# A change to a kernel

A Trainium2 kernel in raw Bass. Each change is traced through the code before it is run; then its result is given, and at the end why.

## The inputs

From the reference program:

~~~python
D_MODEL = 1024
BATCH = 1
SEQ = 256
DEPTH = 2
N_A_LAYERS = DEPTH // 2
N_B_LAYERS = DEPTH - N_A_LAYERS
A_CHUNK = 128
A_GROUPS = 8
A_WIDTH = 2 * D_MODEL
A_GROUP_DIM = A_WIDTH // A_GROUPS
B_HEADS = 16
B_HEAD_DIM = D_MODEL // B_HEADS
B_BLOCK = 256
B_TOPK = 3
B_QCHUNK = 32
N_EXPERTS = 64
TOP_K = 8
N_GROUPS = 8
TOPK_GROUPS = 4
EXPERT_DIM = 256
SHARED_DIM = 256
ROUTED_SCALE = 2.5
MOE_ROW_BLOCK = 128
RMS_EPS = 1e-6
LN_EPS = 1e-5
NEG_INF = -1e30
POOL_GROUPS = 4
POOL_GROUP_DIM = 128
POOL_WIDTH = POOL_GROUPS * POOL_GROUP_DIM
POOL_WINDOWS = (2, 4, 8, 16)
LRU_HEADS = 10
LRU_HEAD_DIM = 128
LRU_WIDTH = LRU_HEADS * LRU_HEAD_DIM
CONV_WIDTH = 4
LRU_C = 8.0
D_FF = 2816
EPS = 1e-6
IN_WIDTH = POOL_WIDTH + 2 * LRU_WIDTH + 2 * D_MODEL
_drawn_inputs = setup_inputs
def setup_inputs(seed=0):
    out = dict(first_inputs(seed))
    for name, value in second_inputs(seed + 1).items():
        if name != "x":
            out[name + "_2"] = value
    return out
def setup_inputs(seed=0):
    import zlib
    import numpy as np
    out = dict(_drawn_inputs(seed))
    spreads = {}
    factors = {'norm_mix': 8.0,
     'norm_ffn': 2.809,
     'a_b_in': 8.0,
     'a_ln_g': 8.0,
     'a_ln_b': 8.0,
     'a_b_s': 8.0,
     'kv_norm': 8.0,
     'kv_ada_b': 8.0,
     'norm_ffn1_2': 4.689,
     'norm_mix_2': 3.841,
     'pool_b_2': 54.765,
     'conv_b_2': 3.251,
     'lru_b_a_2': 48.228,
     'lru_b_x_2': 24.067,
     'norm_ffn2_2': 5.632,
     'final_norm_2': 8.777}
    for name, (base, spread) in spreads.items():
        noise = np.random.default_rng([zlib.crc32(name.encode()), seed]).standard_normal(out[name].shape)
        drawn = base * np.exp(spread * noise) if base else spread * noise
        out[name] = __import__('jax').numpy.asarray(drawn.astype(out[name].dtype))
    for name, factor in factors.items():
        out[name] = (out[name] * factor).astype(out[name].dtype)
    return out
~~~

## The kernel

This version passes the check below. Parts that the changes do not touch are left out, as marked.

~~~python
from contextlib import ExitStack
import concourse.bass as bass
from concourse import mybir
from concourse.alu_op_type import AluOpType as ALU
ACT = mybir.ActivationFunctionType
AX = mybir.AxisListType
F32 = mybir.dt.float32
F32R = mybir.dt.float32r
BF16 = mybir.dt.bfloat16
I32 = mybir.dt.int32
D = 1024
S = 256
NE = 64
RMS_EPS = 1e-6
LN_EPS = 1e-5
NLOW = 7
NMID = 9
NX = 15
NH = 5
# ... lines 20 to 26 stand in the diff
class Mark:
    def __init__(self, sem, value):
        self.sem = sem
        self.value = value
def flat(marks):
    out = []
    for m in marks:
        if isinstance(m, Mark):
            out.append(m)
        elif m is not None:
            out += flat(m)
    return out
class Queue:
# ... lines 40 to 44 left out
    def do(self, build, *after, tell=True):
        top = {}
        for m in flat(after):
            if self.seen.get(m.sem.name, 0) < m.value:
                self.seen[m.sem.name] = m.value
                top[m.sem.name] = m
        self.ops.append(("op", list(top.values()), build, self.sem if tell else None))
        if tell:
            self.told += 1
            return Mark(self.sem, self.told)
        return None
# ... lines 56 to 58 left out
    def blk(self, build, *waits, tell=None, note=False):
        self.ops.append(("op", list(waits), build, self.sem if note else tell))
        if note:
            self.told += 1
            return Mark(self.sem, self.told)
        return None
# ... lines 65 to 85 left out
    def add(self, name, value=1):
# ... lines 87 to 126 left out
def program(nc, I, out, upto=None, start=None):
# ... lines 128 to 130 left out
def _program(nc, ctx, I, out, upto, start):
# ... lines 132 to 140 left out
    X = sb("x", [128, 8, S])
# ... lines 142 to 146 left out
    WT = nc.alloc_sbuf_tensor_at("b_wt", [128, NH * 2048 + 4096], F32, offset=at_wr)
# ... lines 148 to 155 left out
    R = sb("r", [128, S])
# ... lines 157 to 165 left out
    ONE = sb("one", [128, 128])
    MB = sb("mb", [128, 128], BF16)
# ... lines 168 to 173 left out
    ZR = sb("zr", [128, 1])
# ... lines 175 to 178 left out
    AC = sb("ac", [128, 8, 8])
    SM = sb("sm", [128, 64])
    KC = sb("kc", [128, 160])
    PS = ctx.enter_context(nc.psum_tensor("psum", [128, 8, 512], F32))
    def bank(b):
        return PS[:, b, :]
    def f32(ap):
        return ap.bitcast(F32)
    def mm(o, l, r, start, stop, *after, tell=False):
        return pe.do(lambda e: e.matmul(o, l, r, start=start, stop=stop, skip_group_check=True),
                     *after, tell=tell)
    def transpose(o, i, *after, tell=False, start=True):
        k = i.shape[0]
        return pe.do(lambda e: e.matmul(o, i, IDN[0:k, 0:k], start=start, stop=True, is_transpose=True,
                                        skip_group_check=True), *after, tell=tell)
    def a_fn(o, i, fn, *after, bias=0.0, scale=1.0, accum=None):
        return act.do(lambda e: e.activation(o, i, fn, bias=bias, scale=scale, accum_out=accum)
                      if accum is not None else e.activation(o, i, fn, bias=bias, scale=scale), *after)
    def v_tt(o, a, b, op, *after):
        return dve.do(lambda e: e.tensor_tensor(o, a, b, op), *after)
# ... lines 199 to 202 left out
    def v_stt(o, a, s, b, op0, op1, *after):
        return dve.do(lambda e: e.scalar_tensor_tensor(o, a, s, b, op0, op1), *after)
    def v_cs(o, a, b, init, *after):
        return dve.do(lambda e: e.tensor_tensor_scan(o, a, b, init, ALU.mult, ALU.add), *after)
    def v_cp(o, a, *after):
        return dve.do(lambda e: e.tensor_copy(o, a), *after)
    bank_free = [[] for _ in range(8)]
# ... lines 210 to 253 left out
    k_one = dve.do(lambda e: e.memset(ONE[:], 1.0))
# ... lines 255 to 277 left out
    bank_free[7] = [m]
# ... lines 279 to 285 left out
        bank_free[b] = [c]
# ... lines 287 to 292 left out
    def ada_src(w, c, j):
        return ("raw", w[128 * j:128 * (j + 1), 2048 * c:2048 * (c + 1)].unsqueeze(1), 1)
    class Tile:
        pass
    class Stream:
        def __init__(self):
# ... lines 299 to 303 left out
            self.hfree = [[] for _ in range(NH)]
# ... lines 305 to 313 left out
        def load(self):
            while len(self.tiles) < len(plan):
# ... lines 316 to 326 left out
                if kind == "router":
                    self.expert, self.turn = 0, TURN[pos // 3]
                    kind = "raw"
                old = self.last.get(pos)
# ... lines 331 to 347 left out
                t.here = sp.dma(self.sems[pos], self.count[pos], t.ring.rearrange("p (j f) -> p j f", j=j), src,
                                self.freed.get(old), gate)
# ... lines 350 to 354 left out
        def split(self):
            end = self.halves + self.burst
            while self.at < len(self.tiles) and self.at <= self.taken + self.look and self.halves < end:
# ... lines 358 to 362 left out
                if self.hfree[s] is None:
# ... lines 364 to 367 left out
                mh = a_fn(h, src, ACT.Copy, t.here, self.hfree[s])
                q = pool if k in self.relieve else dve
                ml = q.do((lambda l, src, h: lambda e: e.tensor_tensor(l, src, f32(h), ALU.subtract))(l, src, h),
                          mh, t.here)
                self.hfree[s] = None
# ... lines 373 to 378 left out
        def lend(self, *halves):
            for i in halves:
                self.high[i], self.hfree[i] = self.hfree[i], None
# ... lines 382 to 389 left out
        def done_half(self, t, k, mark):
            self.hfree[t.h[k][4]] = [mark]
        def done_raw(self, t, mark):
            self.freed[t.n] = [mark]
            self.load()
    W = Stream()
    def up(t, b, ready, tokens=False, hs=None, halves=(0, 1)):
        o = bank(b)
        xh, xl = hs or (HH, HL)
        for k in halves:
# ... lines 400 to 403 left out
            for w3, mw, rs in ((h3, mh, (xh, xl)), (l3, ml, (xh,))):
                for j in range(4):
                    for c in range(2):
                        for r in rs:
# ... lines 408 to 411 left out
                            m = mm(o[:, 256 * c:256 * (c + 1)], a, x, first, end and k == 1, mw,
# ... lines 413 to 416 left out
    def down(t, banks, uh, ul, ready, first, last):
# ... lines 418 to 422 left out
        def product(c, part, start, stop, tell):
            w, mw, u, k = part
            b = banks[c // 2]
            return mm(bank(b)[:, 256 * (c % 2):256 * (c % 2) + 256], w[:, 128 * c:128 * (c + 1)],
                      u[:, 256 * k:256 * (k + 1)], start and c % 2 == 0, stop, mw, ready,
                      bank_free[b] if start and c % 2 == 0 else None, tell=tell)
        if last:
            for c in range(8):
                for i, part in enumerate(parts[0] + parts[1]):
# ... lines 432 to 437 left out
        for k in range(2):
            for n in (2, 1):
                for c in range(8):
                    for i, part in enumerate(parts[k][0:2] if n == 2 else parts[k][2:3]):
# ... lines 442 to 444 left out
    ufree = [[] for _ in range(NA)]
    ucount = [0]
    def u_slot():
        s = ucount[0] % NA
        ucount[0] += 1
        return s, UH[:, s, :], UL[:, s, :]
    RC = SM[:, 8:10]
    sa_free = [[k_mb], [k_mb]]
    st = {"x": [[] for _ in range(8)], "xr": [[] for _ in range(8)], "acc_free": [], "r_free": []}
    sq_free = [[], []]
    hfree = [[]]
    def two(ap):
        return ap.unsqueeze(1).to_broadcast([128, 2, S])
    def pair(ap):
        return ap.rearrange("p (a s) -> p a s", a=2)
    def table(fn):
        a_fn(SM[:, 10:11], ONE[:, 0:1], fn, k_one)
    def squares(c):
        q = c % 2
        a = a_fn(SQ[:, q, :], X[:, c, :], ACT.Square, st["x"][c], sq_free[q])
        st["xr"][c] = st["xr"][c] + [a]
        if c == 0:
            st["acc"] = a
            return
        first = SQ[:, 0, :] if c == 1 else ACC[:]
        m = pool.do(lambda e: e.tensor_tensor(ACC[:], first, SQ[:, q, :], ALU.add), a, st["acc"],
                    st["acc_free"])
        sq_free[q] = [m]
        if c == 1:
            sq_free[0] = [m]
        st["acc"] = m
    def squares_fast(c):
        if c == 0:
# ... lines 478 to 480 left out
        a = a_fn(o, X[:, c, :], ACT.Square, st["x"][c],
                 sq_free[c % 2] if c > 1 else sa_free[1] if c else st["acc_free"])
        st["xr"][c] = st["xr"][c] + [a]
# ... lines 484 to 492 left out
        if c == 7:
            st["acc"] = v_tt(sums[0], sums[0], sums[1], ALU.add, st["sq"][6], st["sq"][7])
            sa_free[1] = [st["acc"]]
    def rstd_rows(b):
        for t in range(2):
            m = mm(bank(b)[:, t:t + 1], ACC[:, 128 * t:128 * (t + 1)], ONE[:, 0:1], t == 0, True, st["acc"],
                   bank_free[b], k_one, tell=True)
        v = v_ts(RC, bank(b)[:, 0:2], 1.0 / D, RMS_EPS, ALU.mult, ALU.add, m, st.get("rc_free"))
        bank_free[b] = [v]
        st["acc_free"] = [m]
        v = dve.do(lambda e: e.reciprocal(RC, RC), v)
        st["rc"] = a_fn(RC, RC, ACT.Sqrt, v)
        st["rc_free"] = []
    def rstd(b):
        rstd_rows(b)
        rstd_spread(b)
    def rstd_spread(b):
        d = [v_t1(DG[:, t, :], IDN[:], RC[:, t:t + 1], ALU.mult, st["rc"], st.get("dg_free"), k_idn)
             for t in range(2)]
        for t in range(2):
            m = mm(bank(b)[:, 128 * t:128 * (t + 1)], ONE[:], DG[:, t, :], t == 0, True, d[t],
                   bank_free[b] if t == 0 else None, k_one, tell=True)
        st["dg_free"] = [m]
        sq_free[0] = sq_free[0] + [m]
        st["rc_free"] = st["rc_free"] + [d[1]]
        st["r"] = v_cp(R[:], bank(b)[:, 0:256], m, st["r_free"])
        bank_free[b] = [st["r"]]
        st["r_free"] = []
    def plain(gain, ready):
        out = []
        for c in range(8 + 2):
            if c < 8:
                st["res"](c)
                h = a_fn(HH[:, c, :], X[:, c, :], ACT.Copy, st["x"][c], hfree[0], ready, scale=gain[:, c:c + 1])
                squares(c)
                out.append([h])
            if c >= 2:
                k = c - 2
                l = v_stt(HL[:, k, :], X[:, k, :], gain[:, k:k + 1], f32(HH[:, k, :]), ALU.mult, ALU.subtract,
                          out[k][0], hfree[0], ready)
                out[k].append(l)
                st["xr"][k] = st["xr"][k] + out[k]
        return out
    def modulated(a_cols, b_cols, ready, hs=None, free=None, low=(dve, dve)):
        xh, xl = hs or (HH, HL)
        free = free if hs else hfree[0]
# ... lines 539 to 541 left out
        for c in range(8 + 3):
            if c < 8:
                v = v_tt(w(c), X[:, c, :], R[:], ALU.mult, st["x"][c], st["r"], out[c - 4] if c > 3 else sa_free)
                st["xr"][c] = st["xr"][c] + [v]
                out.append([v])
            k = c - 1
            if 0 <= k < 8:
# ... lines 549 to 553 left out
                out[k] = [a_fn(xh[:, k, :], w(k), ACT.Copy, v2, free), v2]
            k = c - 3
            if 0 <= k < 8:
                l = low[k % 2].do((lambda k: lambda e: e.tensor_tensor(xl[:, k, :], w(k), f32(xh[:, k, :]),
                                                                       ALU.subtract))(k), out[k], free)
                out[k] = [out[k][0], l]
        st["r_free"] = st["r_free"] + [v]
        sa_free[0] = sa_free[1] = flat(out[4:])
        return out
    def split_u(s, src, uh, ul, *after, scale=None):
        if scale is None:
            h = a_fn(uh, src, ACT.Copy, after, ufree[s])
            l = v_tt(ul, src, f32(uh), ALU.subtract, h, ufree[s])
        else:
            h = a_fn(uh, src, ACT.Copy, after, ufree[s], scale=scale)
            l = v_stt(ul, src, scale, f32(uh), ALU.mult, ALU.subtract, h, ufree[s])
        return [h, l]
    def residual(marks, base, factor, ready):
        def f(c):
            b = base + c // 2
            k = factor if isinstance(factor, float) else factor[:, c:c + 1]
            x = X[:, c, :]
            m = v_stt(x, bank(b)[:, 256 * (c % 2):256 * (c % 2) + 256], k, x, ALU.mult, ALU.add,
                      marks[c], st["x"][c], st["xr"][c], ready)
            if c % 2:
                bank_free[b] = [m]
            st["x"][c], st["xr"][c] = [m], []
# ... lines 581 to 586 left out
    class Ada:
# ... lines 588 to 590 left out
        def step(self):
# ... lines 592 to 596 left out
            for g in range(4):
                m = mm(bank(2)[32 * g:32 * (g + 1), :], SREP[:, j, :], t.ring[:, 512 * g:512 * (g + 1)],
                       j == 0, j == 7, t.here, k_sc, bank_free[2] if j == 0 else None, tell=g == 3)
            W.done_raw(t, m)
            if j == 7:
                r = v_cp(ROW, bank(2), m, row_free[0])
                bank_free[2] = [r]
                def rest():
                    for i in range(4):
                        m = mm(bank(3)[:, 4 * i:4 * i + 4], ROW[:, 128 * i:128 * (i + 1)], PICK[:], i == 0, True,
# ... lines 607 to 610 left out
    def to_cols(m, half, o, bias, norm=None, extra=None):
        src = bank(3)[:, 0:16].rearrange("p (i g) -> p g i", i=4)[:, 2 * half:2 * half + 2, :]
        v = v_tt(o.rearrange("p (g i) -> p g i", g=2), src, bias.rearrange("p (g i) -> p g i", g=2), ALU.add, m,
                 extra, col_m)
        bank_free[3] = [v]
        return v if norm is None else v_stt(o, o, 1.0, norm, ALU.add, ALU.mult, v, col_m)
    A1, B1, A2, B2, A3, B3, G1, G2 = [AC[:, i, :] for i in range(8)]
    ac = {}
    def ada_b(i, k):
        return cols("ada_b", 48 * i + 8 * k, 8)
    def then_mix(i):
        def f(m):
            ac["b1"] = to_cols(m, 0, B1, ada_b(i, 0), extra=ac.get("read1"))
            ac["a1"] = to_cols(m, 1, A1, ada_b(i, 1), cols("norm_mix", 8 * i, 8), extra=ac.get("read1"))
        return f
    def then_g1(i):
        def f(m):
            ac["g1"] = to_cols(m, 0, G1, ada_b(i, 2), extra=ac.get("g1_read"))
            ac["b2"] = to_cols(m, 1, B2, ada_b(i, 3), extra=ac.get("read2"))
# ... lines 630 to 652 left out
    def gmlp():
# ... lines 654 to 667 left out
        WT = SC[:, 10240:11264]
# ... lines 669 to 671 left out
        def emit():
# ... lines 673 to 688 left out
            hm = modulated(A1, B1, [ac["a1"], ac["b1"]])
# ... lines 690 to 699 left out
            MV = SM[:, 16:20].rearrange("p (t a) -> p t a", t=2)
# ... lines 701 to 723 left out
            for kind, x in seq:
# ... lines 725 to 732 left out
                if i < 8:
# ... lines 734 to 744 left out
                    if i == 7:
# ... lines 746 to 751 left out
                        rc = dve.do(lambda e: e.reciprocal(MV[:, :, 1:2], MV[:, :, 1:2]), ve)
                        sq = a_fn(MV[:, :, 1:2], MV[:, :, 1:2], ACT.Sqrt, rc)
                elif i < 16:
# ... lines 755 to 757 left out
                    m = up(t, b, hm)
# ... lines 759 to 767 left out
                    hfree[0] = [m]
                    if i == 15:
                        ym[0] = spatial(0, V, UT, T1, T2, WT, vn, ut, k12)
                else:
# ... lines 772 to 777 left out
                    ufree[s] = m
                i += 1
            ada_end()
            st["res"] = residual(m, 4, G1, ac["g1"])
            st["scr"] = W.mid = [m[7], row_free[0]]
        def spatial(g, V, UT, T1, T2, WT, vn, ut, k12):
            b = g % 2
            s, uh, ul = u_slot()
            for k in range(2):
                for tt in range(2):
                    f = 256 * g + 128 * k
                    m = mm(bank(b)[:, 256 * k + 128 * tt:256 * k + 128 * (tt + 1)], V[:, tt, f:f + 128],
# ... lines 790 to 792 left out
            for k in range(2):
                c = 2 * g + k
                w = SA[:, k, 0:128]
                q = v_stt(w, T1[:, 128 * g:128 * (g + 1)], col("ln_b", c), T2[:, 128 * g:128 * (g + 1)],
# ... lines 797 to 799 left out
                p = v_stt(z.rearrange("p (a b) -> p a b", a=2),
                          bank(b)[:, 256 * k:256 * (k + 1)].rearrange("p (a b) -> p a b", a=2),
                          col("ln_g", c), w.unsqueeze(1).to_broadcast([128, 2, 128]), ALU.mult, ALU.add, m, q)
                r = v_tt(y, y, z, ALU.mult, p, ut)
# ... lines 804 to 819 left out
    def swiglu(seq, n, hm, factors, after=None):
        u = {}
        held = []
        def evacuate(kind, i, m):
            w = SA[:, i % 2, :]
            b = 2 * (i % 2) + (kind == "b")
            if kind == "a":
                v = v_tt(pair(w), pair(bank(b)), two(R[:]), ALU.mult, m, st["r"], sa_free[i % 2])
                bank_free[b] = [v]
                g = a_fn(w, w, ACT.Silu, v)
                u[i] = pool.do(lambda e: e.tensor_tensor(pair(w), pair(w), two(R[:]), ALU.mult), g, st["r"])
                return
            s, uh, ul = u_slot()
            p = v_tt(w, bank(b), w, ALU.mult, m, u[i])
# ... lines 834 to 836 left out
            st["r_free"] = [u[i]]
            u[i] = (s, uh, ul, r)
        for kind, i, _ in seq:
            t = W.take("split")
            if kind == "d":
                s, uh, ul, r = u[i]
                m = down(t, [4, 5, 6, 7], uh, ul, r, i == 0, i == n - 1)
                ufree[s] = m
# ... lines 845 to 847 left out
            m = up(t, 2 * (i % 2) + (kind == "b"), hm)
            if kind == "b":
                hfree[0] = [m]
# ... lines 851 to 857 left out
    def moe(l):
# ... lines 859 to 872 left out
        LG = D1[:, 0:256]
# ... lines 874 to 876 left out
        TRI = D1[:, 640:704].rearrange("p (g k) -> p g k", g=8)
        ON8 = D1[:, 704:768]
        CT = D1[:, 256:704]
        SCO = area(128).rearrange("p (t e) -> p t e", t=2)
        CHF = area(128)
        CH = CHF.rearrange("p (t e) -> p t e", t=2)
        BI = area(64)
# ... lines 884 to 892 left out
        SW = area(2)
        CUR = area(2)
        WS = area(2)
        JK = area(32)
        NBF = area(66)
        NBX = area(66).bitcast(I32)
        XM = area(512).rearrange("p (j h s) -> p j h s", j=8, h=2)
        XT = area(256)
        SG = area(64)
        HK = area(64)
        HT = area(64)
        PP = area(128).bitcast(BF16).rearrange("p (t s) -> p t s", t=2)
        PG = area(64).bitcast(BF16).rearrange("p (t s) -> p t s", t=2)
        assert at[0] <= MS - 256
        OH = UH[:, 0:2, :].rearrange("p a b -> p (a b)")
        OL = UL[:, 0:2, :].rearrange("p a b -> p (a b)")
        PTS = UH[:, 2, 0:256]
        HF = WT[:, NH * 2048:NH * 2048 + 2048].rearrange("p (j s) -> p j s", j=8)
        XR = WT[:, NH * 2048 + 2048:NH * 2048 + 4096].rearrange("p (t d) -> p t d", t=2)
        sems = {k: sem(f"{k}_{l}") for k in ("PT", "C", "G", "Dd", "F", "E", "aS", "aT", "aP", "aH0", "aH1", "aH2", "aH3",
# ... lines 913 to 926 stand in the diff
                for j in range(4 * k, 4 * k + 4):
                    for c in range(2):
                        m = mm(bank(b)[:, 256 * c:256 * (c + 1)], w[:, j, 128 * c:128 * (c + 1)], HF[:, j, :],
                               j == 0 and c == 0, j == 7, t.here, hm[j], bank_free[b] if j + c == 0 else None,
                               tell=j == 7 and c == 1)
            if m:
                W.done_raw(t, m)
            return m
        def modulated_f(ready):
# ... lines 936 to 952 stand in the diff
            tri = pool.do(lambda e: e.affine_select(TRI, ON8.rearrange("p (g k) -> p g k", g=8),
# ... lines 954 to 968 stand in the diff
            gs = v_tt(GS.rearrange("p t g -> p (t g)").unsqueeze(2), M8[:, :, 0:1], M8[:, :, 1:2], ALU.add, m)
            mine = GS.unsqueeze(3).to_broadcast([128, 2, 8, 8])
            other = GS.unsqueeze(2).to_broadcast([128, 2, 8, 8])
            a = v_tt(GT, other, mine, ALU.is_gt, gs)
            b = v_tt(GE, other, mine, ALU.is_equal, gs)
            c = v_tt(GE, GE, TRI.unsqueeze(1).to_broadcast([128, 2, 8, 8]), ALU.mult, b, tri)
            d = v_tt(GT, GT, GE, ALU.add, a, c)
            r = dve.do(lambda e: e.tensor_reduce(RK, GT, AX.X, ALU.add), d)
            g = v_t1(GM, RK, 3.5, ALU.is_lt, r)
            n = v_ts(RK, GM, 1.0, 1e30, ALU.subtract, ALU.mult, g)
            gm = GM.rearrange("p t g -> p (t g)").unsqueeze(2).to_broadcast([128, 16, 8])
            rk = RK.rearrange("p t g -> p (t g)").unsqueeze(2).to_broadcast([128, 16, 8])
            chg = CHF.rearrange("p (g k) -> p g k", k=8)
            x1 = v_tt(chg, chg, gm, ALU.mult, n, g)
            x2 = v_tt(chg, chg, rk, ALU.add, x1)
# ... lines 984 to 987 left out
            yield
            for c in range(8):
                mm(bank(c // 2)[:, 256 * (c % 2):256 * (c % 2) + 256], OH[:, 128 * c:128 * (c + 1)], PTS, c % 2 == 0,
                   True, zero, bank_free[c // 2])
            mm(bank(7)[:, 128:192], LTR[:], MR[:, 0, :], True, True, q, k_ltr, bank_free[7])
            mm(bank(7)[:, 192:256], LTR[:], MR[:, 1, :], False, False)
            mm(bank(7)[:, 192:256], ONE[:], MR[:, 0, :], False, True)
            mm(bank(7)[0:1, 256:320], ONE[:, 0:1], MR[:, 0, :], False, False)
            m = mm(bank(7)[0:1, 256:320], ONE[:, 0:1], MR[:, 1, :], False, True, tell=True)
            w = v_tt(WT2, SCO, MR, ALU.mult, q)
            sw = dve.do(lambda e: e.tensor_reduce(SW, WT2, AX.X, ALU.add), w)
            rc = dve.do(lambda e: e.reciprocal(SW, SW), sw)
            for tt in range(2):
                w = v_ts(WT2[:, tt, :], WT2[:, tt, :], SW[:, tt:tt + 1], 2.5, ALU.mult, ALU.mult, rc)
            r0 = dve.do(lambda e: e.memset(RNK[:, :, NE:NE + 1], -1000.0), free)
            r = v_stt(RNK[:, :, 0:NE], bank(7)[:, 128:256].rearrange("p (t e) -> p t e", t=2), 1000.0, MR, ALU.add, ALU.mult,
                      m, q)
            r = v_t1(RNK[:, :, 0:NE], RNK[:, :, 0:NE], -1000.0, ALU.add, r)
            c = v_tt(CT[0:1, :].rearrange("p (e i) -> p e i", i=7),
                     bank(7)[0:1, 256:320].unsqueeze(2).to_broadcast([1, 64, 7]),
                     TH[0:1, 0:7].unsqueeze(1).to_broadcast([1, 64, 7]), ALU.is_gt, m, d, x2, k_th)
            bank_free[7] = [c]
            c = dve.do(lambda e: e.tensor_reduce(NBF[0:1, 0:NE], CT[0:1, :].rearrange("p (e i) -> p e i", i=7), AX.X,
                                                 ALU.add), c)
            c = dve.do(lambda e: e.tensor_reduce(NBF[0:1, NE:NE + 1], NBF[0:1, 0:NE], AX.X, ALU.add), c)
            c = v_t1(NBF[0:1, NE:NE + 1], NBF[0:1, NE:NE + 1], NE - 1.0, ALU.add, c)
            nb = v_cp(NBX[0:1, 0:NE + 1], NBF[0:1, 0:NE + 1], c)
            w1 = v_cp(W3[:, :, :, 0:1], WT2.unsqueeze(3), w)
            w2 = v_tt(WD, WT2, W3[:, :, :, 0:1].rearrange("p t e c -> p t (e c)"), ALU.subtract, w1)
# ... lines 1017 to 1022 stand in the diff
            parts = []
            for t in range(2):
                for n in range(2):
                    f = slice(512 * n, 512 * (n + 1))
                    src, r = bank(2 * t + n), RC[:, t:t + 1]
                    a = a_fn(X3[0][:, t, f], src, ACT.Copy, tm[2 * t + n], rc, free, scale=r)
                    parts.append((t, n, f, src, r, a))
            yield
            for t, n, f, src, r, a in parts:
                m = a_fn(XR[:, t, f], src, ACT.Copy, free, hfree[0], scale=r)
                bank_free[2 * t + n] = [m]
                d.append(m)
            d = [pool.do((lambda t: lambda e: e.tensor_tensor(XR[:, t, :], XR[:, t, :], X3[0][:, t, :],
                                                              ALU.subtract))(t), d[2 * t + 1], a) for t in range(2)]
            st["rc_free"] = st["rc_free"] + [m]
            yield
            s = []
            for t in range(2):
                a = a_fn(X3[1][:, t, :], XR[:, t, :], ACT.Copy, d[t])
                s.append(pool.do((lambda t: lambda e: e.tensor_tensor(X3[2][:, t, :], XR[:, t, :], X3[1][:, t, :],
                                                                      ALU.subtract))(t), a))
            yield s
        def blocks(rank, nb, w3, xp, z, between, shared):
            def gather(after):
                for j in range(8):
                    for tt in range(2):
                        for c in range(3):
                            i = 3 * tt + c
                            pe.blk((lambda j, tt, c, i: lambda e: e.matmul(
                                bank(5)[:, 64 * j:64 * j + 64], X3[c][:, tt, 128 * j:128 * (j + 1)],
                                PG[:, tt, :], start=i == 0, stop=i == 5, skip_group_check=True))(j, tt, c, i),
                                *(after if i == 0 and j == 0 else ()), tell=sG if i == 5 and j == 7 else None)
            def combine(note=False):
                marks = []
                for c in range(8):
                    for k, o in enumerate((OH, OL)):
                        marks.append(pe.blk((lambda c, o, k: lambda e: e.matmul(
                            bank(c // 2)[:, 256 * (c % 2):256 * (c % 2) + 256], o[:, 128 * c:128 * (c + 1)], PTS,
                            start=False, stop=k == 1, skip_group_check=True))(c, o, k),
                            *(((vL, "n2"),) if c == 0 and k == 0 else ()),
                            tell=sF if c == 7 and k == 1 else None, note=note and c % 2 == 1 and k == 1))
                return [marks[4 * (c // 2) + 3] for c in range(8)]
            def down_block(td):
                for k in range(2):
                    for c in range(4):
                        end = k == 1 and c == 3
                        pe.blk((lambda k, c: lambda en: en.matmul(
# ... lines 1070 to 1072 left out
                            *((td.here, (aT, "n2"), (vL, "n2")) if k == 0 and c == 0 else ()),
                            tell=sE if end else None)
            def pe_body(e, tg, td, first):
                gu = tg.space[:, 0:4096].rearrange("p (a k) -> p a k", a=2)
                marks = []
                for j in range(8):
                    if j == WAT:
                        for tt in range(2):
                            pe.blk((lambda tt: lambda en: en.matmul(
                                bank(6)[:, 64:67], PP[:, tt, :], W3[:, tt, e, :], start=tt == 0, stop=tt == 1,
                                skip_group_check=True))(tt), *(((vQ, "n2"), (aT, "n2")) if tt == 0 else ()),
                                tell=sW if tt == 1 else None)
                    for c in range(4):
                        once = j == 0 and c == 0
                        end = j == 7 and c == 3
                        m = pe.blk((lambda j, c: lambda en: en.matmul(
                            bank(4)[32 * c:32 * c + 32, 0:128].rearrange("p (a f) -> p a f", a=2),
                            XT[:, 32 * j:32 * j + 32], gu[:, :, 256 * j + 64 * c:256 * j + 64 * c + 64],
                            start=j == 0, stop=j == 7, skip_group_check=True))(j, c),
                            *((tg.here, tg.up.here, (vX, "n2")) if once else ()),
                            tell=sC if end else None, note=once and first)
# ... lines 1094 to 1107 left out
                for k in range(2):
                    pe.blk((lambda k: lambda en: en.matmul(
                        bank(6)[64 * k:64 * k + 64, 0:64], HK, IDN[:].rearrange("p (a k s) -> p a k s", a=2, k=2)[:, :, k, :],
                        start=True, stop=True, skip_group_check=True))(k),
                        *(((vH, "n1"),) if k == 0 else ()), tell=sD if k == 1 else None)
                for tt in range(2):
                    m = pe.blk((lambda tt: lambda en: en.matmul(
                        bank(4)[:, 128 + 128 * tt:256 + 128 * tt], PP[:, tt, :], IDB[:], start=True, stop=True,
                        skip_group_check=True))(tt), *(((aP, "n1"),) if tt == 0 else ()),
                        tell=sPT if tt == 1 else None, note=tt == 0 and first)
                    marks.append(m)
                return marks
            def act_stack(*w):
                def variant(q):
                    def f():
                        p = slice(32 * q, 32 * q + 32)
                        if q == 0:
                            act.blk(lambda en: en.activation(PTS, bank(4)[:, 128:384], ACT.Copy, scale=M0[:]),
                                    *w, (sF, "g"), tell=aP)
                            act.add("g")
                        else:
                            act.blk(lambda en: en.activation(PTS[p, :], bank(4)[p, 128:384], ACT.Copy), *w, tell=aP)
                        for c in range(4):
                            act.blk((lambda c: lambda en: en.activation(
                                OH[p, 256 * c:256 * c + 256], bank(7)[32 * c:32 * c + 32, 0:256], ACT.Copy))(c),
                                *(((sE, "n2"),) if c == 0 else ()), tell=aH[c])
                    return f
                act.one_of_four("q", lambda v: variant((v + 1) % 4))
            def act_body(first):
                act.blk(lambda en: en.activation(SG, bank(4)[:, 0:64], ACT.Silu), (sC, "n2"), tell=aS)
                if not first:
                    act_stack((vH, "n2"))
                act.blk(lambda en: en.activation(HT, bank(6)[:, 0:64], ACT.Copy), (sD, "n2"), tell=aT)
                act.add("n2")
                act.mask("q", "n2", 3)
            def pick(half, *after):
                for tt in range(2):
                    pool.blk((lambda tt: lambda en: en.tensor_scalar(PG[:, tt, 32 * half:32 * half + 32], SL[:, 0:32],
                                                                     CUR[:, tt:tt + 1], None, ALU.is_equal))(tt),
                             *((k_sl, *after) if tt == 0 else ()), tell=vP if tt else None)
            def pool_body(e, last):
                def part(half):
                    def f():
                        pg = PG[:, :, 32 * half:32 * half + 32].unsqueeze(2).to_broadcast([128, 2, 4, 32])
                        pool.blk(lambda en: en.tensor_tensor(PP.rearrange("p t (c s) -> p t c s", c=4), pg, pg,
                                                             ALU.mult), (vP, "n1"), (sPT, "n1"), tell=vQ)
                        if half == 0:
                            pool.add("g")
                        if last:
                            pool.blk(lambda en: en.tensor_tensor(CUR.unsqueeze(2), RNK[:, :, e + 1:e + 2],
                                                                 C32[:, 2:4].unsqueeze(2), ALU.add), (sG, "g"),
                                     tell=vR)
                        else:
                            pool.blk(lambda en: en.tensor_tensor(CUR, CUR, C32[:, 0:2], ALU.add), (sG, "g"), tell=vR)
# ... lines 1162 to 1166 left out
            def gathered():
                a = A2.unsqueeze(2).to_broadcast([128, 8, 64])
                dve.blk(lambda en: en.tensor_tensor(XM.rearrange("p j h s -> p j (h s)"),
                                                    bank(5).rearrange("p (j s) -> p j s", j=8), a, ALU.mult),
                        (sG, "g"), tell=vM)
            def inputs(half, *after):
                b = B2.unsqueeze(2).to_broadcast([128, 8, 32])
                dve.blk(lambda en: en.tensor_tensor(XT.rearrange("p (j s) -> p j s", j=8), XM[:, :, half, :], b,
                                                    ALU.add), *after, tell=vX)
            def dve_stack(q):
                p = slice(32 * q, 32 * q + 32)
                for c in range(4):
                    dve.blk((lambda c: lambda en: en.tensor_tensor(
                        OL[p, 256 * c:256 * c + 256], bank(7)[32 * c:32 * c + 32, 0:256],
                        f32(OH[p, 256 * c:256 * c + 256]), ALU.subtract))(c),
                        (aH[c], "n1"), tell=vL if c == 3 else None)
            def dve_body(first):
                def weight():
                    dve.blk(lambda en: en.tensor_reduce(WS[:, 0:1], bank(6)[:, 64:67], AX.X, ALU.add), (sW, "n1"),
                            tell=vW)
                def hidden():
                    dve.blk(lambda en: en.scalar_tensor_tensor(HK, SG, WS[:, 0:1], bank(4)[:, 64:128], ALU.mult,
                                                               ALU.mult), (aS, "n1"), (vW, "n1"), tell=vH)
# ... lines 1190 to 1193 left out
                def odd():
# ... lines 1195 to 1198 left out
                    inputs(0, (vM, "g"))
                def variant(v):
                    def f():
                        (odd if v % 2 == 0 else even)()
                        dve_stack((v + 2) % 4)
                    return f
                if first:
                    even()
                else:
                    dve.one_of_four("q", variant)
                dve.add("n1")
                dve.mask("q", "n1", 3)
            free = flat(ufree)
            pe.set(n1=1, n2=2, n3=2, q=2, o=0)
# ... lines 1213 to 1234 stand in the diff
            pool.do(lambda en: en.nop(), nb, tell=False)
            act.fetch(NBX[0:1, NE:NE + 1])
            act_body(True)
            act.loop(lambda: act_body(False))
            act_stack((sPT, "n2"))
            dve.fetch(NBX[0:1, NE:NE + 1])
            dve_body(True)
            dve.loop(lambda: dve_body(False))
            dve.one_of_four("q", lambda v: lambda: dve_stack((v + 2) % 4))
            prev = None
            for e in range(NE):
                tg = W.take("gate")
                tg.up = W.take("up")
                td = W.take("down")
                marks = pe_body(e, tg, prev and prev[1], True)
                if prev:
                    W.done_raw(prev[0], marks[0])
                    W.done_raw(prev[0].up, marks[0])
                    W.done_raw(prev[1], marks[-2])
# ... lines 1254 to 1261 left out
            down_block(td)
            m = pe.blk(lambda en: en.matmul(bank(6)[:, 64:67], PP[:, 0, :], W3[:, 0, 0, :], start=True, stop=True,
                                            skip_group_check=True), (aT, "n2"), note=True)
            for t in (tg, tg.up, td):
                W.done_raw(t, m)
            fin = [a_fn(JK[:, 14:15], ZR[:], ACT.Copy), v_cp(JK[:, 15:16], ZR[:]),
                   pool.do(lambda e: e.tensor_tensor(JK[:, 13:14], ZR[:], ZR[:], ALU.add))]
            shared(1)
            pe.blk(lambda en: en.nop(), (aP, "n2"))
            pe.add("n2")
            return m, fin, combine(True)
        def emit():
            bi = load_small(sp, "rbias", BI, I["moe_bias"][l].unsqueeze(0).to_broadcast([128, 64]), st["scr"])
# ... lines 1275 to 1282 stand in the diff
                for t in range(2):
                    b = 2 * t + c // 4
# ... lines 1285 to 1299 stand in the diff
            w = SA[:, 0, :]
            a = up_f(W.take("raw"), 4, hm)
            g = a_fn(w, bank(4), ACT.Silu, a, sa_free[0])
            bank_free[4] = [g]
            rank, nb, w3 = next(routed)
            t = W.take("raw")
            up_f(t, 6, hm, (0,))
            p = []
            def between():
                b = up_f(t, 6, hm, (1,))
                hfree[0] = [b, *xp]
                p.append(v_tt(w, bank(6), w, ALU.mult, b, g))
                bank_free[6] = [p[0]]
            down = []
            def shared(k):
                if k == 0:
                    down.append(W.take("raw"))
                for c in range(8):
                    x = mm(bank(c // 2)[:, 256 * (c % 2):256 * (c % 2) + 256],
                           down[0].ring[:, 1024 * k + 128 * c:1024 * k + 128 * (c + 1)],
                           w[:, 256 * k:256 * (k + 1)], False, False, down[0].here, p, tell=c == 7)
                sa_free[0] = [x]
                if k:
                    W.done_raw(down[0], x)
            m, fin, ym = blocks(rank, nb, w3, xp, z, between, shared)
            for i in range(4, 8):
                bank_free[i] = [m, *fin]
            W.hfree = [flat([W.freed[W.last[p]] for p in range(NMID, NX) if p in W.last])] * NH
            for i in range(NA):
                ufree[i] = ym
            st["res"] = residual(ym, 0, G2, ac["g2"])
            st["scr"] = [m, *fin, ym[7]]
# ... lines 1332 to 1334 left out
    def attention():
# ... lines 1336 to 1349 left out
        MX = SM[:, 20:28]
        SU = SM[:, 28:60].rearrange("p (q h) -> p q h", q=2)
        H2 = MEMR[:, BUF - SCR + 6144:BUF - SCR + 8192].bitcast(F32R).rearrange("p (j s) -> p j s", j=8)
        L2 = MEMR[:, BUF - SCR + 8192:BUF - SCR + 10240].bitcast(F32R).rearrange("p (j s) -> p j s", j=8)
        def emit():
            free = st["scr"]
            row_free[0] = flat([row_free[0], free])
# ... lines 1357 to 1359 left out
            table(ACT.Sqrt)
# ... lines 1361 to 1363 left out
            ac["g2_read"] = flat(st["x"])
            for _ in range(2):
                adakv.step()
            rstd(4)
            hm = modulated(A1, B1, [ac["a1"], ac["b1"]])
            ac["read1"] = flat(hm)
# ... lines 1370 to 1372 left out
            for i in range(4):
# ... lines 1374 to 1376 left out
                m = up(t, b, hm)
                e = v_cp(QT[:, 2 * i:2 * i + 2, :], pair(bank(b)), m, free)
# ... lines 1379 to 1383 left out
                if i == 2:
                    ada_end()
                    h2 = modulated(A3, B3, [ac["a3"], ac["b3"]], (H2, L2), free)
                    ac["read3"] = flat(h2)
            hfree[0] = [m]
            for i in range(8):
                t = W.take("split")
                b = 4 + i % 2
                if i < 4:
                    m = up(t, b, h2, hs=(H2, L2))
                    e = v_cp(KT[:, 2 * i:2 * i + 2, :], pair(bank(b)), m, free)
                else:
                    m = up(t, b, h2, tokens=True, hs=(H2, L2))
                    f = 256 * (i - 4)
                    e = v_cp(VV[:, :, f:f + 256], bank(b).rearrange("p (t f) -> p t f", t=2), m, free)
# ... lines 1399 to 1403 left out
            pfree = [[free], [free]]
            tfree = [[free], [free]]
            om = {}
            def scores(h):
# ... lines 1408 to 1411 left out
                mm(o[:, 0:128], QT[r, c, 0:128], KT[r, c, 0:128], True, False, evq, evk, bank_free[b])
                mm(o[:, 128:384], QT[r, c, 128:256], KT[r, c, 0:256], False, False)
                mm(o[:, 0:128], IDB[:], MB[:], False, False, k_mb, k_idb)
                return mm(o[:, 256:384], IDB[:], MB[:], False, True, tell=True)
            def soft(h, m):
# ... lines 1417 to 1421 left out
                for q in range(2):
                    src = o[:, 0:128] if q == 0 else o[:, 128:384]
                    r = dve.do((lambda q, src, mx: lambda e: e.tensor_reduce(mx[:, q:q + 1], src, AX.X, ALU.max))(
# ... lines 1425 to 1433 left out
            def tposes(h, y):
# ... lines 1435 to 1440 left out
                e = a_fn(PT[:, b, :], o[:, 0:384], ACT.Copy, m, tfree[b])
                bank_free[4 + b] = [e]
                return e
            def values(h, e, y):
# ... lines 1445 to 1450 left out
                mm(o0, p[:, 0:128], v[:, 0, :], k == 0, True, e, evk, bank_free[b] if k == 0 else None)
                mm(o1, p[:, 128:256], v[:, 0, :], False, False)
                m = mm(o1, p[:, 256:384], v[:, 1, :], False, True, tell=True)
# ... lines 1454 to 1457 left out
                rc = dve.do((lambda su: lambda e: e.reciprocal(su, su))(su), y)
                w = SA[:, g % 2, :]
                d = v_tt(w.rearrange("p (q h f) -> p q h f", q=2, h=4), o.rearrange("p (q h f) -> p q h f", q=2, h=4),
                         su.unsqueeze(3).to_broadcast([128, 2, 4, 64]), ALU.mult, m, rc, sa_free[g % 2])
# ... lines 1462 to 1505 left out
    def store(gain):
# ... lines 1507 to 1527 left out
        rc = st["rc"]
# ... lines 1529 to 1541 left out
    def twice(norm, gain):
# ... lines 1543 to 1548 left out
        free = st["scr"]
# ... lines 1550 to 1607 left out
    def ffn(l, gain, wu, wd, norm=None):
        groups = [((wu, i), (wu, NG + i), (wd, i)) for i in range(NG)]
        seq = swiglu_plan(groups)
        def emit():
            if norm is None:
                hm = plain(cols(gain, 8 * l, 8), col_m)
                factors = {("a", 0): lambda: rstd_rows(3), ("b", 0): lambda: rstd_spread(3)}
                m = swiglu(seq, NG, hm, factors)
            else:
# ... lines 1617 to 1619 left out
                hm, factors, after = twice(norm, cols(gain, 8 * l, 8))
# ... lines 1621 to 1623 left out
    def hybrid(l):
# ... lines 1625 to 1645 left out
        def emit():
            free = st.get("scr")
            hm = plain(cols("nm2", 8 * l, 8), col_m)
# ... lines 1649 to 1696 left out
            def gates(twa, twx):
                W.burst = 1
                wa = twa.ring.rearrange("p (h e) -> p h e", h=10)
# ... lines 1700 to 1978 left out
~~~

## The check

Each version is built for the chip and then run in the instruction-level simulator with its race detector on. The run must end, and the outputs must be finite and agree with the reference within bounds. A version can fail by a data race, a semaphore race, a deadlock, NaN or inf, wrong values, a read of memory that it has not written, or a refusal by the build. The simulator fills memory that was never written with NaN and refuses most reads of bytes that still belong to an earlier tile.

## Change 1, to the kernel above

~~~diff
--- before.py
+++ after.py
@@ -20,7 +20,9 @@
 NA = 3
 LOOK = 2
 WAT = 6
-TURN = [[1, 2, 0, 3, 4], [2, 0, 1, 3, 4], [2, 0, 1, 3, 4]]
+MODD = (0,)
+MODT = ()
+TURN = [[1, 4, 2, 3, 0], [2, 0, 1, 3, 4], [2, 0, 1, 3, 4]]
 SCR = 12800
 MS = 7680
 BUF = 28672
@@ -913,14 +915,38 @@
                                              "vP", "vQ", "vW", "vH", "vM", "vX", "vL", "vR", "W", "PG")}
         sPT, sC, sG, sD, sF, sE, aS, aT, aP, aH0, aH1, aH2, aH3, vP, vQ, vW, vH, vM, vX, vL, vR, sW, sPG = sems.values()
         aH = [aH0, aH1, aH2, aH3]
-        def logits(hm):
+        WA = XM.rearrange("p j h s -> p j (h s)")
+        CB, CROW = XT[0:64, 0:128], XT[:, 128:192]
+        def logits():
             t = W.take("raw")
             w = t.ring.rearrange("p (j f) -> p j f", j=8)
-            for j in range(8):
-                m = mm(bank(7)[0:64, 0:256], w[:, j, :], HF[:, j, :], j == 0, j == 7, t.here, hm[j],
-                       bank_free[7] if j == 0 else None, tell=j == 7)
-            W.done_raw(t, m)
-            return m
+            wa = pool.do(lambda e: e.tensor_tensor(WA, w, A2.unsqueeze(2).to_broadcast([128, 8, 64]), ALU.mult),
+                         t.here, ac["a2"], st["scr"])
+            for c in range(8):
+                yield
+                for j in [*range(4), 4] if c == 4 else [c] if c > 4 else []:
+                    if j == 0:
+                        for k in range(8):
+                            mb = mm(bank(5)[0:64, 256:257], w[:, k, :], B2[:, k:k + 1], k == 0, k == 7, t.here,
+                                    ac["b2"], bank_free[5] if k == 0 else None, tell=k == 7)
+                        W.done_raw(t, [wa, mb])
+                    m = mm(bank(5)[0:64, 0:256], WA[:, j, :], X[:, j, :], j == 0, j == 7, wa, st["x"][j], tell=j == 7)
+            st["xr"] = [[*x, m] for x in st["xr"]]
+            ac["read2"] = [wa, mb]
+            b = v_cp(CB, bank(5)[0:64, 256:257].to_broadcast([64, 128]), mb, st["scr"])
+            c = v_cp(LG[0:64, :], bank(5)[0:64, 0:256], m, st["scr"])
+            bank_free[5] = [c]
+            m = transpose(bank(7)[:, 128:192], CB, b, bank_free[7], tell=True)
+            for tt in range(2):
+                n = transpose(bank(7)[:, 64 * tt:64 * tt + 64], LG[0:64, 128 * tt:128 * (tt + 1)], c, tell=tt == 1)
+            r = v_cp(CROW, bank(7)[:, 128:192], m)
+            yield
+            for tt in range(2):
+                m = v_stt(SCO[:, tt, :], bank(7)[:, 64 * tt:64 * tt + 64], RC[:, tt:tt + 1], CROW, ALU.mult, ALU.add,
+                          n, r, st["rc"], st["scr"])
+            bank_free[7] = [m]
+            st["rc_free"] = st["rc_free"] + [m]
+            yield m
         def up_f(t, b, hm, halves=(0, 1)):
             w = t.ring.rearrange("p (j f) -> p j f", j=8)
             for k in halves:
@@ -936,17 +962,19 @@
             out = []
             for c in range(8 + 1):
                 if c < 8:
-                    v = v_tt(HF[:, c, :], X[:, c, :], R[:], ALU.mult, st["x"][c], st["r"], hfree[0])
+                    q = dve if c in MODD else pool
+                    v = q.do((lambda c: lambda e: e.tensor_tensor(HF[:, c, :], X[:, c, :], R[:], ALU.mult))(c),
+                             st["x"][c], st["r"], hfree[0])
                     st["xr"][c] = st["xr"][c] + [v]
                     out.append([v])
                 k = c - 1
                 if k >= 0:
                     o, a, b = HF[:, k, :], A2[:, k:k + 1], B2[:, k:k + 1]
-                    if k % 2:
+                    if k in MODT:
                         out[k].append(v_ts(o, o, a, b, ALU.mult, ALU.add, out[k], ready))
                     else:
                         out[k].append(a_fn(o, o, ACT.Identity, out[k], ready, bias=b, scale=a))
-            st["r_free"] = st["r_free"] + [v]
+            st["r_free"] = st["r_free"] + flat([o[0] for o in out])
             return out
         def constants():
             one = dve.do(lambda e: e.memset(ON8, 1.0), st["scr"])
@@ -954,15 +982,10 @@
                                                     pattern=[[1, 8], [-1, 8]], compare_op=ALU.is_gt, fill=0.0,
                                                     base=0, channel_multiplier=0), one)
             return tri, pool.do(lambda e: e.tensor_copy(PTS, ZR[:].to_broadcast([128, 256])), k_zr, flat(ufree))
-        def route(m, bi, tri, zero, xp):
+        def route(m, bi, tri, zero):
             free = st["scr"]
-            c = v_cp(LG[0:64, :], bank(7)[0:64, 0:256], m, free)
-            next(xp)
-            for tt in range(2):
-                m = transpose(bank(7)[:, 64 * tt:64 * tt + 64], LG[0:64, 128 * tt:128 * (tt + 1)], c,
-                              tell=tt == 1)
-            s = a_fn(SCO, bank(7)[:, 0:128].rearrange("p (t e) -> p t e", t=2), ACT.Sigmoid, m, free)
-            bank_free[7] = [s]
+            s = a_fn(SCO, SCO, ACT.Sigmoid, m)
+            yield
             ch = v_tt(CH, SCO, BI.unsqueeze(1).to_broadcast([128, 2, 64]), ALU.add, s, bi)
             for g in range(16):
                 m = dve.do((lambda g: lambda e: e.max(M8[:, g, :], CHF[:, 8 * g:8 * g + 8]))(g), ch)
@@ -1017,6 +1040,17 @@
             w3 = v_cp(W3[:, :, :, 1:2], WD.unsqueeze(3), w2)
             w4 = v_tt(W3[:, :, :, 2:3], WD.unsqueeze(3), W3[:, :, :, 1:2], ALU.subtract, w3)
             yield [r, r0], nb, [w4]
+        def starts(z):
+            free = flat([ufree, st["scr"]])
+            for i in range(2):
+                act.blk((lambda i: lambda en: en.activation(JK[:, i:i + 1], ZR[:], ACT.Copy))(i), z, *free, tell=aP)
+                act.blk((lambda i: lambda en: en.activation(JK[:, 2 + i:3 + i], ZR[:], ACT.Copy))(i), tell=aT)
+            for c in range(4):
+                act.blk((lambda c: lambda en: en.activation(JK[:, 8 + c:9 + c], ZR[:], ACT.Copy))(c), tell=aH[c])
+            for i, s in enumerate((vL, vL, vL, sPT, sPT, sE, sE, sG, vX, vH, vM, sC, sD)):
+                dve.blk((lambda i: lambda en: en.tensor_copy(JK[:, 16 + i:17 + i], ZR[:]))(i), *free, tell=s)
+            z64 = ZR[:].unsqueeze(2).to_broadcast([128, 2, 64])
+            pool.blk(lambda en: en.tensor_tensor(PG, z64, z64, ALU.mult), *free, tell=sPG)
         def x_parts(tm, rc):
             free = st["scr"]
             d = []
@@ -1213,22 +1247,13 @@
             act.set(n2=2, q=2, g=1)
             dve.set(n1=1, q=1, g=2)
             pool.set(n1=1, o=1, g=1)
-            for i in range(2):
-                act.blk((lambda i: lambda en: en.activation(JK[:, i:i + 1], ZR[:], ACT.Copy))(i), z, *free, tell=aP)
-                act.blk((lambda i: lambda en: en.activation(JK[:, 2 + i:3 + i], ZR[:], ACT.Copy))(i), tell=aT)
-            for c in range(4):
-                act.blk((lambda c: lambda en: en.activation(JK[:, 8 + c:9 + c], ZR[:], ACT.Copy))(c), tell=aH[c])
-            for i, s in enumerate((vL, vL, vL, sPT, sPT, sE, sE, sG, vX, vH, vM, sC, sD)):
-                dve.blk((lambda i: lambda en: en.tensor_copy(JK[:, 16 + i:17 + i], ZR[:]))(i), *free, tell=s)
-            z64 = ZR[:].unsqueeze(2).to_broadcast([128, 2, 64])
-            pool.blk(lambda en: en.tensor_tensor(PG, z64, z64, ALU.mult), *free, tell=sPG)
             pool.blk(lambda en: en.tensor_tensor(CUR.unsqueeze(2), RNK[:, :, 0:1], C32[:, 2:4].unsqueeze(2), ALU.add),
                      *rank, k_c32, k_sl, tell=sPG)
             pick(0, Mark(sPG, 2))
+            between()
             gather((Mark(vP, 2), *xp, *flat(bank_free[5])))
             gathered()
             inputs(0, Mark(vM, 2))
-            between()
             pe.do(lambda en: en.nop(), nb, w3, k_idb, k_idn, bank_free[4], bank_free[6], bank_free[7], tell=False)
             act.do(lambda en: en.nop(), nb, k_m0, tell=False)
             dve.do(lambda en: en.nop(), nb, tell=False)
@@ -1275,8 +1300,11 @@
             W.spare = W.mid
             W.lend(*range(NH))
             tri, z = constants()
+            starts(z)
             tm = [None] * 4
             table(ACT.Sqrt)
+            lg = logits()
+            next(lg)
             for c in range(8):
                 st["res"](c)
                 squares_fast(c)
@@ -1285,15 +1313,19 @@
                     tm[b] = transpose(bank(b)[:, 128 * (c % 4):128 * (c % 4) + 128], X[:, c, 128 * t:128 * (t + 1)],
                                       st["x"][c], bank_free[b] if c % 4 == 0 else None, tell=True)
                 st["xr"][c] = st["xr"][c] + [tm[b]]
-            rstd(4)
+                next(lg)
+            rstd_rows(4)
             rc = st["rc"]
             table(ACT.Sigmoid)
+            lm = next(lg)
+            rstd_spread(4)
+            routed = route(lm, bi, tri, z)
+            next(routed)
             xp = x_parts(tm, rc)
             next(xp)
             hm = modulated_f([ac["a2"], ac["b2"]])
-            ac["read2"] = flat(hm)
-            lm = logits(hm)
-            routed = route(lm, bi, tri, z, xp)
+            ac["read2"] += flat(hm)
+            next(xp)
             next(routed)
             table(ACT.Silu)
             xp = next(xp)
~~~

### Trace

1. The diff, in order.
- Constants: new MODD and MODT; `TURN[0]` becomes `[1, 4, 2, 3, 0]`, the ring order of the expert tiles.
- `logits` becomes a generator. It uses WA (the bytes of XM), CB and CROW (the bytes of XT), LG, SCO, and banks 5 and 7.
- `modulated_f` moves its products to Pool for c = 1..7, and its affine step wholly to ACT.
- `route` starts from SCO and gains a yield.
- `starts(z)` takes the JK and PG openers out of `blocks` and adds `st["scr"]` to their waits.
- `between()` moves ahead of `gather`.
- `emit` threads `next(lg)` through the loop, and splits `rstd(4)` into rows and spread.

2. TURN. `TURN[pos // 3]` stays a permutation of five groups. The load and gate lines are left out, so nothing can be concluded for or against it.

3. Generator trips. The first `next(lg)` emits `wa` and stops at c = 0. Main trips 0..3 resume it over empty lists. Trip 4 runs j = 0..4, after `st["res"](4)`. Trips 5 and 6 run j = 5 and 6. Trip 7 runs j = 7 and goes on through `r` to the next yield. Could bank 5 still hold the previous layer's sums? With base 4, bank 5 is read by `res(2)` and `res(3)`, and `bank_free[5]` is set at c = 3, before trip 4. Bank 7 is released by `res(7)` in trip 7, before the transposes. Both are closed by `bank_free`.

4. Arithmetic. WA[d,e] = w·A2; bank 5 columns 0:256 hold the sum of WA·X, and column 256 the sum of w·B2. After the transpose, SCO = value·RC + CROW, with RC[:, t] per token. That equals the router product of X·R·A2 + B2. CB [64,128] transposes to [128,64], every row holding the bias. The values agree up to rounding.

5. Accumulation bits in bank 5. `mb` runs k = 0..7 with start at k = 0. Then the j = 0 matmul starts and clears the bits of the whole bank on quadrants 0 and 1. The PSUM page of the Trainium skill says that only bits are cleared, not data, and the `mb` group is finished, so column 256 survives.

6. Who reads bank 5, and when? `b = v_cp(CB, bank(5)[0:64, 256:257]..., mb, st["scr"])` waits for `mb` only. In PE order, `mb` is followed by X products j = 0..7 into `bank(5)[0:64, 0:256]`. On DVE, `b` stands after `res(7)` and the sums of `squares_fast(7)`. PE product j = 7 waits `st["x"][7]`, which is `res(7)`. So j = 7 starts after `res(7)`, and `b` also comes after it. Is there an edge between the two? `b` does not wait `m`; only the next line, `c`, does. Product j = 7 does not wait `b`. None exists. Both touch bank 5, partitions 0:64, at disjoint columns. The PSUM page of the Trainium skill states that a TensorE write and a VectorE read on one bank and quadrant collide even at disjoint columns.

7. Bank 7. `m = transpose(bank(7)[:, 128:192], CB, b, bank_free[7], tell=True)` is followed by two transposes into columns 0:64 and 64:128, which wait `c`. Then `r = v_cp(CROW, bank(7)[:, 128:192], m)`. DVE order is b, c, r. When `c` finishes, PE may start both transposes and DVE may start `r`, whose own wait is the first transpose, not `n`. The writes cover all 128 partitions of bank 7, and so does the read. Nothing orders `r` against the two writes; the shared predecessor `c` brings them close together.

8. Could the check be blind to banks? The printed kernel orders such pairs deliberately. `act_stack((vH, "n2"))` holds the ACT read of bank 4 columns 128:384 until DVE has finished columns 64:128, and `dve_stack` follows ACT quadrant by quadrant through `aH[c]`. The check names bank conflicts among data races.

9. The SCO step waits both `n` and `r`, so the later DVE reads of bank 7 are ordered. `bank_free[7]` is that last `v_stt`, and DVE issue with its waits covers `r`. The gap lies only in the two reads above.

10. XM and XT reuse. PE reads WA until `m`; `gathered()` rewrites XM only after the PE gather. CROW is read by `v_stt` before SCO, the Sigmoid and the rank, long before `inputs(0)`. CB's reader is awaited by `r`. These close.

11. X hazards. `st["xr"] = [[*x, m] ...]` adds the last PE product to every chunk, so the next residual waits. The ring release carries `[wa, mb]`, nested one deeper; `flat` recurses.

12. `modulated_f`. The Pool products wait `st["x"][c]`, `st["r"]` and `hfree[0]`; ACT waits `out[k]`; `r_free` now gathers all eight first marks, covering both queues. It holds.

13. `starts`. The openers keep their counts: aP 2, aT 2, vL 3, sPT 2, sE 2, and sPG 1 before the CUR write makes 2, matching `Mark(sPG, 2)`. PG and JK are guarded by `st["scr"]`, and PTS by `z`.

14. Yields. `route` is advanced three times and its third yield returns rank, nb and w3; `x_parts` is advanced three times and its third returns `s`. `between()` needs `hm`, `t` and `g`, all emitted earlier, and its PE work waits nothing later, so no cycle forms. RC is guarded by `rc_free`, which gains the SCO read before `rstd_spread` adds `d[1]`.

15. Weighing. Values, counts and reuse hold as far as printed. Two DVE reads share a bank with unordered PE writes: `r` against the two LG transposes in bank 7 is the closer pair, and `b` against product j = 7 in bank 5 is met first. The forecast is a data race of the PSUM bank kind, with the hidden tile-loading lines as a lesser doubt.

Verdict before the run: it fails with a data race (chance of passing: 22 in 100).

### Result

The version failed with a data race.

~~~text
PsumBankConflict: PSUM bank conflict (core 0): DVE READ(psum) and the earlier PE WRITE(psum) both use PSUM bank 5, partitions 0-31, and nothing orders them: the earlier instruction is PE instruction #1394 and engine DVE is only synchronized with PE instructions through #1383.
Prior Instruction I-1626 :  PE Matmult out=[dt.float32@psum_set+2560:[[4096, 64], [1, 256]]] in=[dt.float32@b_x_set+1536:[[2048, 128], [1, 256]], dt.float32@b_mem_set+26476:[[28672, 128], [1, 64]]] start_tensor_calc=False stop_tensor_calc=False tile_size=(128, 64) tile_position=(0, 0) 
Current Instruction I-52837 : DVE TensorCopy wait:S[m_pe]>=124 out=[dt.float32@b_mem_set+26604:[[28672, 64], [1, 128]]] in=[dt.float32@psum_set+2816:[[4096, 64], [0, 128]]]  update:S[m_dve]++1
~~~

## Trying a fix

Step 6 found this fault: the DVE TensorCopy reading psum+2816 is `b`, whose m_pe wait of 124 is `mb`. The earlier Matmult at psum+2560 is a WA product. A repair can make `b` wait for the last product `m`, which covers `mb`. Step 7's `r` can take the same cure: waiting for `n`.

~~~diff
--- before.py
+++ after.py
@@ -934,5 +934,5 @@
             st["xr"] = [[*x, m] for x in st["xr"]]
             ac["read2"] = [wa, mb]
-            b = v_cp(CB, bank(5)[0:64, 256:257].to_broadcast([64, 128]), mb, st["scr"])
+            b = v_cp(CB, bank(5)[0:64, 256:257].to_broadcast([64, 128]), m, st["scr"])
             c = v_cp(LG[0:64, :], bank(5)[0:64, 0:256], m, st["scr"])
             bank_free[5] = [c]
@@ -940,5 +940,5 @@
             for tt in range(2):
                 n = transpose(bank(7)[:, 64 * tt:64 * tt + 64], LG[0:64, 128 * tt:128 * (tt + 1)], c, tell=tt == 1)
-            r = v_cp(CROW, bank(7)[:, 128:192], m)
+            r = v_cp(CROW, bank(7)[:, 128:192], n)
             yield
             for tt in range(2):
~~~

All bank 5 products finish before `b`, and all three bank 7 transposes before `r`. Later marks of the same PE queue cover the earlier ones, and neither `m` nor `n` depends on its new reader, so no cycle forms and no count changes. The remaining risk is a second fault that this one hid: the ring order in `TURN`, the moved openers, or `between()` ahead of `gather`. The printed marks argue for a pass. Chance of passing: 77 in 100.

The patched version failed with a data race.

~~~text
RaceCondition: Single-core race (core 0)
WRITE(b_sm) without proper synchronization with prior op WRITE(b_sm) which is Activation instruction #157, but this WRITE is only synchronized with Activation instructions through #156.
Prior Instruction I-49839 : ACT Activation out=[dt.float32@b_sm_set+10:[[64, 128], [1, 1]]] in=[dt.float32@b_one_set:[[128, 128], [1, 1]], 0, 1, 0] func=ActivationFunctionType.Sigmoid  update:S[m_act]++1
Current Instruction I-49870 : ACT Activation out=[dt.float32@b_sm_set+10:[[64, 128], [1, 1]]] in=[dt.float32@b_one_set:[[128, 128], [1, 1]], 0, 1, 0] func=ActivationFunctionType.Silu  update:S[m_act]++1
~~~

### A second try, on top of the first

The bank conflict is gone, and a fault that it hid now shows. `table` writes `SM[:, 10:11]`, the b_sm_set+10 of both instructions, and waits only for `k_one`. Activation #157 is the Sigmoid call and the current write is the Silu call. The diff pulls `table(ACT.Sigmoid)` ahead of the score steps. Until `table(ACT.Silu)`, ACT then runs `s`, the first copies of `x_parts`, the affine steps and the XR copies. These wait for the SCO steps, PE transposes, X products and free lists, and none of those marks follows #157, so ACT is known only through #156. A repair can order each table write after the previous one. Keeping the mark of the last call inside `table` does so at every call.

~~~diff
--- before.py
+++ after.py
@@ -461,5 +461,5 @@
         return ap.rearrange("p (a s) -> p a s", a=2)
     def table(fn):
-        a_fn(SM[:, 10:11], ONE[:, 0:1], fn, k_one)
+        st["table"] = a_fn(SM[:, 10:11], ONE[:, 0:1], fn, k_one, st.get("table"))
     def squares(c):
         q = c % 2
~~~

The Silu write now waits for the Sigmoid call's mark on ACT's own semaphore. That mark belongs to an earlier instruction of the same queue, so the wait can always be met, and no increment is added. `flat` drops the None of the first call. What could still fail is another overlap exposed by the reordering, such as a buffer of `modulated_f` or `x_parts` in left-out lines, or the expert tile order. The printed hazards otherwise look closed. Chance of passing: 76 in 100.

The patched version passed the check.

The pass confirms the orders at the two reported faults, `b` and the `table` writes. It does not prove the `r` hunk, which no run tested alone, and the patched version was not run on a chip. The patch cures the bank conflict, giving up the overlap of `b` with the WA products and that of `r` with the two `LG` transposes. The table wait orders a cell that no printed line reads, at every call. As far as the printed code shows, no result depends on that order, so this hunk only quiets the check. "The diff pulls `table(ACT.Sigmoid)` ahead of the score steps" is false: that call is a context line, already before `logits`.

## Why change 1 failed

A TensorE write and a VectorE read may not meet in one PSUM bank and quadrant, even at disjoint columns; the message and the PSUM page of the Trainium skill both say so. If they overlap, a chip raises `PSUM_COLLISION` and the read mostly returns wrong data. Before the change, the single `LG` copy from bank 7 waited for the told j = 7 matmul, and the transposes waited for that copy. Matmuls complete in program order, so one told mark covers the earlier ones.

The second fault is a write after a write on one engine: the race detector wants a chain of waits between them, and queue order alone does not satisfy it. The old chain ran through data. The router matmuls waited for `hm[j]`, whose ACT affine steps stand after `table(ACT.Sigmoid)`. `LG`, the transposes and the Sigmoid step followed them. The change computes the scores from `WA` and X, and the `SCO` steps wait on ACT only through `st["rc"]`, the Sqrt before that table call. The chain was cut while the call stayed in place.

The trace in hindsight. Step 6 decided the first failure. One detail is off in step 15, "`b` against product j = 7 in bank 5 is met first": the bank is right, but the reported write is j = 6 (1536/256). Step 6 likewise tested only j = 7, though j = 6 is equally unordered.

Step 7 names a further gap, at `r`. The patched version closes it by waiting for `n`; its own failure was not run.

The trace missed the second failure. Step 12 followed the waits of the affine steps but did not ask what the old `logits` had gained from `hm[j]`, so the two `table` writes were not compared. Step 9's "The gap lies only in the two reads above" holds for the PSUM banks that it discusses, not for the change as a whole.

The result confirms step 8's conclusion that bank conflicts are checked. Its sentence "The check names bank conflicts among data races" is false, though: the check as printed names a data race and does not mention banks.

Step 2 left `TURN` to left-out lines, and the pass shows no fault there.

To carry over. When a new matmul group shares a PSUM bank and quadrant with a finished one, check that each read of the finished columns is ordered against the later group too: for example, the read waits for that group's last matmul, or that group's first matmul waits for the read. When a change removes a data dependence, look for writes elsewhere that were ordered only through it, even two writes of one engine.
